# A change to a kernel

A Trainium2 kernel in Tile for eight cores. Each change is traced through the code before it is run; then its result is given, and at the end why.

## The inputs

From the reference program:

~~~python
D_MODEL = 2048
BATCH = 1
SEQ = 512
DEPTH = 1
CHUNK = 64
Q_BLOCK = 2 * CHUNK
MIX_WIDTH = D_MODEL
ATTN_WIDTH = MIX_WIDTH // 2
ATTN_HEADS = 8
ATTN_HEAD_DIM = ATTN_WIDTH // ATTN_HEADS
LRU_WIDTH = MIX_WIDTH - ATTN_WIDTH
LRU_BLOCKS = 8
LRU_BLOCK_DIM = LRU_WIDTH // LRU_BLOCKS
CONV_WIDTH = 4
LRU_C = 8.0
OFF_Q = 0
OFF_K = OFF_Q + ATTN_WIDTH
OFF_V = OFF_K + ATTN_WIDTH
OFF_F = OFF_V + ATTN_WIDTH
OFF_LX = OFF_F + ATTN_HEADS
OFF_LY = OFF_LX + LRU_WIDTH
IN_COLS = OFF_LY + LRU_WIDTH
PEER_HEADS = 8
PEER_N_KEYS = 128
PEER_N_EXPERTS = PEER_N_KEYS * PEER_N_KEYS
PEER_QUERY_DIM = 256
PEER_HALF = PEER_QUERY_DIM // 2
PEER_TOPK = 16
PEER_TOKEN_BLOCK = 128
N_ADA = 6
EPS = 1e-6
kernel_name = 'hymba_fox_rglru_peer_adaln'
_drawn_inputs = setup_float32
def setup_float32(seed: int = 0) -> dict:
    key = jax.random.key(0)
    ks = jax.random.split(key, 26)
    f32 = jnp.float32
    L, D = DEPTH, D_MODEL
    def nrm(k, shape, scale):
        return jax.random.normal(k, shape, f32) * scale
    a0 = jax.random.uniform(ks[12], (L, LRU_WIDTH), f32, 0.9, 0.999) ** (1.0 / LRU_C)
    return {
        'x': nrm(ks[0], (BATCH, SEQ, D), 1.0),
        'c': nrm(ks[1], (BATCH, D), 1.0),
        'w_ada': nrm(ks[2], (L, D, N_ADA * D), 0.5 * D ** -0.5),
        'b_ada': nrm(ks[3], (L, N_ADA * D), 0.01),
        'g_mix': 1.0 + nrm(ks[4], (L, D), 0.05),
        'w_in': nrm(ks[5], (L, D, IN_COLS), D ** -0.5),
        'b_f': jax.random.uniform(ks[6], (L, ATTN_HEADS), f32, 1.0, 4.0),
        'conv_w': nrm(ks[7], (L, CONV_WIDTH, LRU_WIDTH), CONV_WIDTH ** -0.5),
        'conv_b': nrm(ks[8], (L, LRU_WIDTH), 0.01),
        'lru_w_a': nrm(ks[9], (L, LRU_BLOCKS, LRU_BLOCK_DIM, LRU_BLOCK_DIM), LRU_BLOCK_DIM ** -0.5),
        'lru_b_a': nrm(ks[10], (L, LRU_WIDTH), 0.01),
        'lru_w_x': nrm(ks[11], (L, LRU_BLOCKS, LRU_BLOCK_DIM, LRU_BLOCK_DIM), LRU_BLOCK_DIM ** -0.5),
        'lru_b_x': nrm(ks[13], (L, LRU_WIDTH), 0.01),
        'lru_lambda': jnp.log(a0) - jnp.log1p(-a0),
        'g_attn_out': 1.0 + nrm(ks[14], (L, ATTN_WIDTH), 0.05),
        'g_lru_out': 1.0 + nrm(ks[15], (L, LRU_WIDTH), 0.05),
        'w_out': nrm(ks[16], (L, MIX_WIDTH, D), MIX_WIDTH ** -0.5),
        'g_ffn': 1.0 + nrm(ks[17], (L, D), 0.05),
        'peer_w_q': nrm(ks[18], (L, D, PEER_HEADS * PEER_QUERY_DIM), D ** -0.5),
        'peer_k1': nrm(ks[19], (L, PEER_HEADS, PEER_N_KEYS, PEER_HALF), PEER_HALF ** -0.5),
        'peer_k2': nrm(ks[20], (L, PEER_HEADS, PEER_N_KEYS, PEER_HALF), PEER_HALF ** -0.5),
        'peer_u': nrm(ks[21], (L, PEER_N_EXPERTS, D), D ** -0.5),
        'peer_v': nrm(ks[22], (L, PEER_N_EXPERTS, D), 1.0),
        'g_final': 1.0 + nrm(ks[23], (D,), 0.05),
    }
def setup_float32(seed=0):
    import zlib
    import numpy as np
    out = dict(_drawn_inputs(seed))
    spreads = {}
    factors = {'conv_b': 3.893,
     'lru_b_a': 39.652,
     'lru_b_x': 8.0,
     'g_attn_out': 2.847,
     'g_lru_out': 2.672}
    for name, (base, spread) in spreads.items():
        noise = np.random.default_rng([zlib.crc32(name.encode()), seed]).standard_normal(out[name].shape)
        drawn = base * np.exp(spread * noise) if base else spread * noise
        out[name] = __import__('jax').numpy.asarray(drawn.astype(out[name].dtype))
    for name, factor in factors.items():
        out[name] = (out[name] * factor).astype(out[name].dtype)
    return out
def setup_inputs():
    return {k: jnp.asarray(v).astype(jnp.bfloat16) for k, v in setup_float32(0).items()}
~~~

## The kernel

This version passes the check below. Parts that the changes do not touch are left out, as marked.

~~~python
import numpy as np
import concourse.bass as bass
import concourse.tile as tile
from concourse import mybir
F32 = mybir.dt.float32
BF = mybir.dt.bfloat16
U32 = mybir.dt.uint32
ALU = mybir.AluOpType
ACT = mybir.ActivationFunctionType
AX = mybir.AxisListType
GROUPS = [list(range(8))]
A8 = ("core_a", "core_b", "hbm")
EPS = 1e-6
NEG = -1.0e30
def input_shard_spec():
    return {
        "conv_w": (None, None, A8),
        "conv_b": (None, A8),
        "lru_w_a": (None, A8, None, None),
        "lru_b_a": (None, A8),
        "lru_w_x": (None, A8, None, None),
        "lru_b_x": (None, A8),
# ... lines 23 to 32 left out
def _consts():
    p = np.arange(128)
    ident = np.eye(128, dtype=np.float32)
    ones = np.ones((128, 128), np.float32)
    mask = np.where(p[None, :] <= p[:, None], 0.0, NEG).astype(np.float32)
    bs = (p[:, None] % 32 == p[None, :] % 32).astype(np.float32)
    return np.concatenate([ident, ones, mask, bs], 1)
def _consts_bf():
    import ml_dtypes
    p = np.arange(128)
    ident = np.eye(128)
    iota = np.tile(p[None, :], (128, 1)).astype(np.float64)
    m = np.arange(32)
    sela = (p[:, None] % 16 == m[None, :]).astype(np.float64)
    ones = np.ones((128, 32))
    tri = p[:, None] <= p[None, :]
    return np.concatenate([ident, iota, sela, ones, tri, np.ones((128, 128))], 1).astype(ml_dtypes.bfloat16)
def _band():
    import ml_dtypes
    x = np.arange(960)
    return (x[:, None] - 448 == np.arange(64)[None, :]).astype(ml_dtypes.bfloat16)
def kernel(tc, ins, outs):
# ... lines 55 to 57 left out
    V, S, G, P = nc.vector, nc.scalar, nc.gpsimd, nc.tensor
# ... lines 59 to 63 left out
    with ExitStack() as es:
        cp = es.enter_context(tc.sbuf_pool(name="const", bufs=1))
        blk = es.enter_context(tc.sbuf_pool(name="blk", bufs=13))
        big = es.enter_context(tc.sbuf_pool(name="big", bufs=1))
        es2 = ExitStack()
        wk = es2.enter_context(tc.sbuf_pool(name="wk", bufs=2))
# ... lines 70 to 72 left out
        def bank(shape=(128, 512), dt=F32):
            t = ps.tile(list(shape), dt, tag="b", name="pb")
            return t
        def blkt(shape, dt=BF):
            return blk.tile(shape, dt, tag="blk", name="blk")
        cf = cp.tile([128, 512], F32, name="cf")
        cb = cp.tile([128, 576], BF, name="cb")
        c_r = cp.tile([16, 128], BF, name="c_r")
# ... lines 81 to 84 left out
        identb, iotab, sela = cb[:, 0:128], cb[:, 128:256], cb[:, 256:288]
        onesb, trib, allb = cb[:, 288:320], cb[:, 320:448], cb[:, 448:576]
        wada_v = w_ada[0, :, :].rearrange("(k p) (j d) -> p k j d", p=128, j=6)
        def load_ada(j):
            t0 = blkt([128, 8, 256])
            t1 = blkt([128, 8, 256])
            for h, t in ((0, t0), (1, t1)):
                nc.sync.dma_start(out=t[:], in_=wada_v[:, 8 * h:8 * h + 8, j, bass.ds(pid * 256, 256)])
            return t0, t1
        def load_x(i):
            t = blkt([128, 2048])
            nc.sync.dma_start(out=t[:], in_=x[0, 128 * i:128 * i + 128, :])
            xt.append(t)
# ... lines 98 to 102 left out
        brow = cp.tile([1, 6, 256], BF, name="brow")
# ... lines 104 to 106 left out
        gmixr = cp.tile([1, 256], BF, name="gmixr")
# ... lines 108 to 111 left out
        win = big.tile([128, 16, 641], BF, name="win", tag="S1")
        w_in = ins["w_in"][0, :, :].rearrange("(k p) n -> p k n", p=128)
        def load_win(o, d, n):
            nc.sync.dma_start(out=win[:, :, d:d + n], in_=w_in[:, :, bass.ds(pid * n + o, n)])
        load_win(3080, 256, 128)
        def colload(name, src, n=1):
            t = cp.tile([128, n], BF, name=name + "_b")
            with nc.allow_non_contiguous_dma("small"):
                nc.sync.dma_start(out=t[:], in_=src)
            f = cp.tile([128, n], F32, name=name)
            G.tensor_copy(f[:], t[:])
            return f
        def vec(n):
            return ins[n][0, :].rearrange("(p o) -> p o", o=1)
        lam = colload("lam", vec("lru_lambda"))
        cw = colload("cw", ins["conv_w"][0, :, :].rearrange("i c -> c i"), 4)
        cbv = colload("cbv", vec("conv_b"))
        lba = colload("lba", vec("lru_b_a"))
        lbx = colload("lbx", vec("lru_b_x"))
        lwa = cp.tile([128, 128], BF, name="lwa")
        nc.sync.dma_start(out=lwa[:], in_=ins["lru_w_a"][0, 0, :, :])
        lwx = cp.tile([128, 128], BF, name="lwx")
        nc.sync.dma_start(out=lwx[:], in_=ins["lru_w_x"][0, 0, :, :])
        load_win(4104, 384, 128)
        load_win(2048, 512, 128)
        with nc.allow_non_contiguous_dma("f column"):
            load_win(3072, 640, 1)
        bf8 = cp.tile([1, 1], BF, name="bf8")
        nc.sync.dma_start(out=bf8[:], in_=ins["b_f"][0:1, bass.ds(pid, 1)])
        bf8f = cp.tile([1, 1], F32, name="bf8f")
        G.tensor_copy(bf8f[:], bf8[:])
        load_win(0, 0, 128)
        load_win(1024, 128, 128)
        gat = colload("gat", vec("g_attn_out"))
        glr = colload("glr", vec("g_lru_out"))
        R = big.tile([128, 6, 2048], BF, name="R")
        uT = []
        def load_u(e):
            nc.sync.dma_start(out=R[:, e % 4, :], in_=ins["peer_u"][0, 128 * e:128 * e + 128, :])
        def transpose_u(e, engines="AV"):
            ur = R[:, e % 4, :]
            ut = blkt([128, 16, 128])
            for h in range(2):
                pb = bank([128, 1024], BF)
                for k in range(8):
                    P.transpose(pb[:, 128 * k:128 * k + 128], ur[:, 1024 * h + 128 * k:1024 * h + 128 * k + 128], identb)
                (V.tensor_copy if engines[h] == "V" else S.copy)(ut[:, 8 * h:8 * h + 8, :].rearrange("p k e -> p (k e)"), pb[:])
            uT.append(ut)
        gffnr = cp.tile([1, 256], BF, name="gffnr")
        nc.sync.dma_start(out=gffnr[:], in_=ins["g_ffn"][0:1, bass.ds(pid * 256, 256)])
        for j in (2, 4, 3, 5):
            ada[j] = load_ada(j)
        wo = [blkt([128, 8, 256]) for _ in range(2)]
        for h in range(2):
            nc.sync.dma_start(out=wo[h][:], in_=ins["w_out"][0, :, :].rearrange("(k p) n -> p k n", p=128)[:, 8 * h:8 * h + 8, :])
        for e in range(4):
            load_u(e)
        xs = big.tile([128, 4, 256], BF, name="xs")
        nc.sync.dma_start(out=xs[:], in_=x[0, :, :].rearrange("(i p) d -> p i d", p=128)[:, :, bass.ds(pid * 256, 256)])
        wq = [R[:, 4 + h, :].rearrange("p (k n) -> p k n", k=8) for h in range(2)]
        for h in range(2):
            nc.sync.dma_start(out=wq[h], in_=ins["peer_w_q"][0, :, :].rearrange("(k p) n -> p k n", p=128)[:, 8 * h:8 * h + 8, :])
        kks = cp.tile([128, 2, 128], BF, name="kks")
        nc.sync.dma_start(out=kks[:, 0, :], in_=ins["peer_k1"][0, 0, :, :])
        nc.sync.dma_start(out=kks[:, 1, :], in_=ins["peer_k2"][0, 0, :, :])
        selt = cp.tile([128, 4, 64], BF, name="selt")
        nc.sync.dma_start(out=selt[:], in_=band_d[bass.ds(448 - pid * 64, 512), :].rearrange("(i p) t -> p i t", p=128))
        gfr = cp.tile([128, 512], BF, name="gfr")
        for q in range(4):
            nc.sync.dma_start(out=gfr[32 * q:32 * q + 32, :], in_=ins["g_final"][512 * q:512 * q + 512].rearrange("(o f) -> o f", o=1).to_broadcast([32, 512]))
        ms = tc.manual_schedule(engines={mybir.EngineType.PE, mybir.EngineType.Activation, mybir.EngineType.DVE})
        ms.__enter__()
        eps_c = cp.tile([128, 1], F32, name="eps_c")
        V.memset(eps_c[:], EPS)
        def rsqrt_mean(dst, src, n):
            S.activation(dst, src, ACT.Ln, scale=1.0 / n, bias=eps_c[:])
            S.activation(dst, dst, ACT.Exp, scale=-0.5)
        def hilo(src, w, name):
            t = wk.tile([128, 2, w], BF, name=name)
            V.tensor_copy(t[:, 0, :], src)
            V.tensor_sub(t[:, 1, :], src, t[:, 0, :])
            return t
        def spread(out, hl, i, rhs, start=True, stop=True):
            for b in range(2):
                P.matmul(out, lhsT=hl[:, b, i:i + 1].to_broadcast([128, 128]), rhs=rhs,
                         start=start and b == 0, stop=stop and b == 1)
        def allgather(dst, src, pat="R p f -> S p R f"):
            with tc.collective(replica_groups=GROUPS, shared_outs=[dst], sems=1) as cc:
                (rc,) = cc.sems
                inc = cc.remote_dma_broadcast_einops(dst, src, remote_sem=rc, repeat=pat)
                cc.wait_inc(rc, inc, acquire=[dst])
        def alltoall(dst, src, pat):
            with tc.collective(replica_groups=GROUPS, shared_outs=[dst], sems=1) as cc:
                (rc,) = cc.sems
                inc = cc.remote_dma_broadcast_einops(dst, src, remote_sem=rc, rearrange=pat)
                cc.wait_inc(rc, inc, acquire=[dst])
        pc0 = bank([128, 16], BF)
        P.transpose(pc0[:], c_r[:], identb[0:16, 0:16])
        scf = cp.tile([128, 16], F32, name="scf")
        sct = cp.tile([128, 16], F32, name="sct")
        scb = cp.tile([128, 16], BF, name="scb")
# ... lines 213 to 216 left out
        S.preload_act_table_set("natural_log_exp_and_others")
        def mod_mm(j):
            pm = bank([1, 256])
            for k in range(16):
                P.matmul(pm[:], lhsT=scb[:, k:k + 1], rhs=ada[j][k // 8][:, k % 8, :], start=(k == 0), stop=(k == 15))
            return pm
        def mod_scale(dst, pm, j, g):
            r = wk.tile([1, 256], F32, name="modrow")
            V.tensor_tensor(r[:], pm[:], brow[:, j, :], ALU.add)
            V.scalar_tensor_tensor(dst, r[:], 1.0, g, ALU.add, ALU.mult)
        def to_cols(g, j, name):
            pb = bank([128, 2, 8])
            for h in range(2):
                P.matmul(pb[:, h, :], lhsT=g[:, 256 * j + 128 * h:256 * j + 128 * h + 128], rhs=identf[0:8, 0:8],
                         start=True, stop=True)
            t = cp.tile([128, 16], F32, name=name)
            V.tensor_copy(t[:].rearrange("p (r h) -> p h r", h=2), pb[:])
            return t
        m1 = cp.tile([1, 512], F32, name="m1")
# ... lines 236 to 238 left out
        g1 = cp.tile([8, 512], F32, name="g1")
        allgather(g1[:], m1[:], "R p f -> S (R p) f")
        ssx = cp.tile([128, 4], F32, name="ssx")
        rsx = cp.tile([128, 4], F32, name="rsx")
        htt = big.tile([128, 16, 512], BF, name="htt", tag="S2")
        ht = [htt[:, k, :] for k in range(16)]
        def x_stat(i):
            junk = big.tile([128, 2048], BF, name="junk", tag="S3")
            r = rsx[:, i:i + 1]
            S.activation(junk[:], xt[i][:], ACT.Square, accum_out=ssx[:, i:i + 1])
            rsqrt_mean(r, ssx[:, i:i + 1], 2048)
            V.tensor_scalar(xt[i][:], xt[i][:], r, None, ALU.mult)
        def x_tr(i, engines):
            for h in range(2):
                pb = bank([128, 8, 128], BF)
                for k in range(8):
                    P.transpose(pb[:, k, :], xt[i][:, 1024 * h + 128 * k:1024 * h + 128 * k + 128], identb)
                (V.tensor_copy if engines[h] == "V" else S.copy)(htt[:, 8 * h:8 * h + 8, 128 * i:128 * i + 128], pb[:])
# ... lines 257 to 271 left out
        sp = cp.tile([128, 4], F32, name="sp")
# ... lines 273 to 279 left out
        hb = cp.tile([128, 2], F32, name="hb")
        V.tensor_scalar(hb[:, 0:1], lba[:], 0.5, None, ALU.mult)
        V.tensor_scalar(hb[:, 1:2], lbx[:], 0.5, None, ALU.mult)
        def proj(d):
            pb = bank()
            for k in range(16):
                P.matmul(pb[:], lhsT=win[:, k, d:d + 128], rhs=ht[k], start=(k == 0), stop=(k == 15))
            return pb
        def ftile(name):
            return tf.tile([128, 512], F32, name=name, tag="f")
        def htile(name):
            return th.tile([128, 512], BF, name=name, tag="h")
        msg = big.tile([128, 2, 520], BF, name="msg")
# ... lines 293 to 321 left out
        bfc = cp.tile([128, 1], F32, name="bfc")
        V.tensor_copy(bfc[:], bfb[:])
        vn = th.tile([128, 4, 128], BF, name="vn", tag="h")
        fc = wk.tile([128, 4], F32, name="fc", bufs=1)
# ... lines 326 to 331 left out
        fa = wk.tile([128, 4], F32, name="fa", bufs=1)
# ... lines 333 to 335 left out
        fm = wk.tile([128, 4], F32, name="fm", bufs=1)
        V.tensor_scalar(fm[:], fc[:], 0.0, None, ALU.min)
        nlf = wk.tile([128, 4], F32, name="nlf", bufs=1)
        V.tensor_sub(nlf[:], fa[:], fm[:])
        nls = wk.tile([128, 3], F32, name="nls", bufs=1)
# ... lines 341 to 352 left out
        pq = proj(0)
# ... lines 354 to 366 left out
        PT = [htile(f"PT{j}") for j in range(4)]
# ... lines 368 to 374 left out
        def softmax_a(i):
            n = 128 * (i + 1)
            pb = pl[i]
            lg = ftile("lg")
            if i:
                V.tensor_add(lg[:, 0:n - 128], pb[:, 0:n - 128], ncum[:, 0:n - 128])
            V.tensor_add(lg[:, n - 128:n], pb[:, n - 128:n], ncd[:, n - 128:n])
            mx = wk.tile([128, 4], F32, name="mx", bufs=4)
            V.reduce_max(mx[:, 0:1], lg[:, 0:n], axis=AX.X)
            V.tensor_scalar(mx[:, 1:2], mx[:, 0:1], -1.0, None, ALU.mult)
            pr = ftile("pr")
            S.activation(pr[:, 0:n], lg[:, 0:n], ACT.Exp, bias=mx[:, 1:2], accum_out=mx[:, 2:3])
            return pr, mx
        def softmax_b(i, pr, mx):
            n = 128 * (i + 1)
            V.reciprocal(mx[:, 3:4], mx[:, 2:3])
            p = htile("prb")
            V.tensor_scalar(p[:, 0:n], pr[:, 0:n], mx[:, 3:4], None, ALU.mult)
            pt = bank([128, 512], BF)
            for j in range(i + 1):
                P.transpose(pt[:, 128 * j:128 * j + 128], p[:, 128 * j:128 * j + 128], identb)
            for j in range(i + 1):
                S.copy(PT[j][:, 128 * i:128 * i + 128], pt[:, 128 * j:128 * j + 128])
        mga = cp.tile([1, 768], F32, name="mga")
        mrg = big.tile([128, 2, 8, 520], BF, name="mrg", tag="S3")
        def merge(u):
            po = bank([128, 256])
            for i in (2 * u, 2 * u + 1):
                for j in range(i + 1):
                    P.matmul(po[:, 128 * (i % 2):128 * (i % 2) + 128], lhsT=vn[:, j, :], rhs=PT[j][:, 128 * i:128 * i + 128],
                             start=(j == 0), stop=(j == i))
            V.tensor_scalar(msg[:, u, 0:256], po[:], gat[:], None, ALU.mult)
            sqa = th.tile([128, 256], BF, name="sqa", tag="h")
            S.activation(sqa[:], po[:], ACT.Square)
# ... lines 409 to 414 left out
            V.tensor_sub(msg[:, u, 516:520], pst[:], msg[:, u, 512:516])
            allgather(mrg[:, u], msg[:, u])
        m2 = cp.tile([1, 256], F32, name="m2")
        gcol = cp.tile([128, 6], F32, name="gcol")
        s0 = softmax_a(0)
        s1 = softmax_a(1)
        pm2 = mod_mm(2)
        softmax_b(0, *s0)
        softmax_b(1, *s1)
        merge(0)
        s2 = softmax_a(2)
        s3 = softmax_a(3)
        transpose_u(0, "VA")
        load_u(4)
        pm4 = mod_mm(4)
        softmax_b(2, *s2)
        V.tensor_tensor(mga[:, 0:256], pm2[:], brow[:, 2, :], ALU.add)
        softmax_b(3, *s3)
        mod_scale(mga[:, 256:512], pm4, 4, gffnr[:])
        merge(1)
        xsT = big.tile([128, 2, 512], BF, name="xsT")
        for h in range(2):
            pb = bank([128, 512], BF)
            for i in range(4):
                P.transpose(pb[:, 128 * i:128 * i + 128], xs[:, i, 128 * h:128 * h + 128], identb)
            S.copy(xsT[:, h, :], pb[:])
        es2.close()
        wk = es.enter_context(tc.sbuf_pool(name="wk2", bufs=2, reuse_waits="tile"))
        mid = big.tile([128, 10, 512], F32, name="mid", tag="S1")
        msg2 = big.tile([128, 2, 520], BF, name="msg2")
        x1n = big.tile([128, 4, 256], BF, name="x1n")
        sqx = wk.tile([128, 2, 512], BF, name="sqx", bufs=1)
        zr = big.tile([128, 2, 8, 520], BF, name="zr", tag="S2")
        g2 = cp.tile([8, 256], F32, name="g2")
        def halves(ap):
            return ap.rearrange("p (a t) -> p a t", a=2)
        def wout_stats(u):
            st = wk.tile([128, 4], F32, name="st")
            V.tensor_reduce(st[:], mrg[:, u, :, 512:520].rearrange("p r (t s) -> p s r t", t=2), axis=AX.XY, op=ALU.add)
            rsm = wk.tile([128, 4], F32, name="rsm")
            rsqrt_mean(rsm[:], st[:], 1024)
            return hilo(rsm[:], 4, "rsh")
        def wout_mm(u, h):
            pp = bank([128, 2, 256])
            for a in range(2):
                for r in range(8):
                    P.matmul(pp[:, a, :], lhsT=wo[a][:, r, 128 * h:128 * h + 128], rhs=mrg[:, u, r, 256 * a:256 * a + 256],
                             start=(r == 0), stop=(r == 7))
            return pp
        def wout_scale(u, rsh):
            pb = bank([128, 4, 128])
            for i in range(4):
                spread(pb[:, i, :], rsh, i, identb)
            S.copy(mid[:, 2 + u, :], pb[:].rearrange("p a t -> p (a t)"))
        def wout_post(u, h, pp):
            rsb = halves(mid[:, 2 + u, :])
            x1T = halves(mid[:, u, :])
            t = halves(mid[:, 4 + h, :])
            V.scalar_tensor_tensor(t, pp[:], gcol[:, h:h + 1], rsb, ALU.mult, ALU.mult)
            V.tensor_add(t[:, 0, :], t[:, 0, :], xsT[:, h, 256 * u:256 * u + 256])
            V.tensor_add(x1T[:, h, :], t[:, 0, :], t[:, 1, :])
            S.activation(sqx[:, h, 256 * u:256 * u + 256], x1T[:, h, :], ACT.Square)
            V.tensor_scalar(msg2[:, u, 256 * h:256 * h + 256], x1T[:, h, :], gcol[:, 2 + h:3 + h], None, ALU.mult)
        def wout_send(u):
            ps2 = bank([128, 2])
            for i in range(2):
                for h in range(2):
                    P.matmul(ps2[:, i:i + 1], lhsT=sqx[:, h, 256 * u + 128 * i:256 * u + 128 * i + 128], rhs=onesb[:, 0:1],
                             start=(h == 0), stop=(h == 1))
            V.tensor_copy(msg2[:, u, 512:514], ps2[:])
            V.tensor_sub(msg2[:, u, 514:516], ps2[:], msg2[:, u, 512:514])
            allgather(zr[:, u], msg2[:, u])
        def mod_cols(a, b):
            pgc = bank([128, 6])
            for j in range(a, b):
                P.matmul(pgc[:, j:j + 1], lhsT=mga[:, 128 * j:128 * j + 128], rhs=onesf[0:1, 0:1], start=True, stop=True)
            V.tensor_copy(gcol[:, a:b], pgc[:, a:b])
        rsh0 = wout_stats(0)
        ppa = wout_mm(0, 0)
        mod_cols(0, 4)
        wout_scale(0, rsh0)
        wout_post(0, 0, ppa)
        ppb = wout_mm(0, 1)
        pm3 = mod_mm(3)
        wout_post(0, 1, ppb)
        V.tensor_tensor(mga[:, 512:768], pm3[:], brow[:, 3, :], ALU.add)
        mod_cols(4, 6)
        for u in range(2):
            V.tensor_copy(msg2[:, u, 516:518], gcol[:, 4:6])
            V.tensor_sub(msg2[:, u, 518:520], gcol[:, 4:6], msg2[:, u, 516:518])
        wout_send(0)
        rsh1 = wout_stats(1)
        ppa = wout_mm(1, 0)
        wout_scale(1, rsh1)
        wout_post(1, 0, ppa)
        ppb = wout_mm(1, 1)
        transpose_u(1, "AA")
        load_u(5)
        pm5 = mod_mm(5)
        wout_post(1, 1, ppb)
        wout_send(1)
        kkT = cp.tile([128, 2, 128], BF, name="kkT")
        pkk = bank([128, 2, 128], BF)
        for h in range(2):
            P.transpose(pkk[:, h, :], kks[:, h, :], identb)
        S.copy(kkT[:], pkk[:])
        sh2 = cp.tile([128, 8, 2], F32, name="sh2")
        def x1_rows(u):
            for i in range(2):
                pb = bank([128, 256])
                for h in range(2):
                    P.transpose(pb[:, 128 * h:128 * h + 128], mid[:, u, 256 * h + 128 * i:256 * h + 128 * i + 128], identf)
                S.copy(x1n[:, 2 * u + i, :], pb[:])
        def h2v(k, u):
            return zr[:, u, k // 2, 256 * (k % 2):256 * (k % 2) + 256]
        qq = wk.tile([128, 2, 512], BF, name="qq", bufs=1)
        scs = []
        def h2_stats(u):
            st2 = wk.tile([128, 2], F32, name="st2")
            V.tensor_reduce(st2[:], zr[:, u, :, 512:516].rearrange("p r (t s) -> p s r t", t=2), axis=AX.XY, op=ALU.add)
            rs2 = wk.tile([128, 2], F32, name="rs2")
            rsqrt_mean(rs2[:], st2[:], 2048)
            rs2h = hilo(rs2[:], 2, "rs2h")
            if u == 0:
                V.tensor_add(sh2[:], zr[:, 0, :, 516:518], zr[:, 0, :, 518:520])
            return rs2h
        def h2_scale(u, rs2h):
            prs = bank([128, 256])
            for i in range(2):
                spread(prs[:, 128 * i:128 * i + 128], rs2h, i, identb)
            S.copy(mid[:, 6, 256 * u:256 * u + 256], prs[:])
        def h2_apply(u):
            for k in range(16):
                tmp = mid[:, 7 + k % 3, 256 * u:256 * u + 256]
                V.tensor_mul(tmp, h2v(k, u), mid[:, 6, 256 * u:256 * u + 256])
                if k % 8 == 7:
                    V.tensor_scalar(h2v(k, u), tmp, sh2[:, k // 2, k % 2:k % 2 + 1], None, ALU.add)
                else:
                    S.activation(h2v(k, u), tmp, ACT.Identity, bias=sh2[:, k // 2, k % 2:k % 2 + 1])
        def queries(u):
            pq = [bank([128, 256]) for _ in range(2)]
            for k in range(16):
                for h in range(2):
                    P.matmul(pq[h][:], lhsT=wq[k // 8][:, k % 8, 128 * h:128 * h + 128], rhs=h2v(k, u), start=(k == 0), stop=(k == 15))
            for h in range(2):
                V.tensor_copy(qq[:, h, 256 * u:256 * u + 256], pq[h][:])
            for i in (2 * u, 2 * u + 1):
                pb = bank([128, 2, 128])
                for h in range(2):
                    P.matmul(pb[:, h, :], lhsT=qq[:, h, 128 * i:128 * i + 128], rhs=kkT[:, h, :], start=True, stop=True)
                sc = wk.tile([128, 2, 128], F32, name="sc", bufs=4)
                S.copy(sc[:], pb[:])
                scs.append(sc)
        gta = big.tile([128, 16, 512], BF, name="gta", tag="S3")
        def score_mm(e, u):
            pb = bank([128, 256])
            for k in range(16):
                P.matmul(pb[:], lhsT=uT[e][:, k, :], rhs=h2v(k, u), start=(k == 0), stop=(k == 15))
            return pb
        def score_act(e, u, pb):
            S.activation(gta[:, e, 256 * u:256 * u + 256], pb[:], ACT.Gelu_apprx_tanh)
        def score(e, u):
            score_act(e, u, score_mm(e, u))
        iotai = iotab[:, 0:16]
        v16 = wk.tile([128, 4, 2, 16], F32, name="v16", bufs=1)
        i16 = wk.tile([128, 4, 2, 16], U32, name="i16", bufs=1)
        vs = wk.tile([128, 4, 16], F32, name="vs", bufs=1)
        ic = wk.tile([128, 4, 16], U32, name="ic", bufs=1)
        info = wk.tile([128, 3, 64], BF, name="info", bufs=1)
        nms = wk.tile([128, 4, 4], F32, name="nms", bufs=1)
        def topk(i):
            sc = scs[i]
            for h in range(2):
                tm = wk.tile([128, 128], F32, name="tm", bufs=1)
                V.max(v16[:, i, h, 0:8], sc[:, h, :])
                V.max_index(i16[:, i, h, 0:8], v16[:, i, h, 0:8], sc[:, h, :])
                V.match_replace(tm[:], v16[:, i, h, 0:8], sc[:, h, :], -3.0e38)
                V.max(v16[:, i, h, 8:16], tm[:])
                V.max_index(i16[:, i, h, 8:16], v16[:, i, h, 8:16], tm[:])
            cd = wk.tile([128, 16, 16], F32, name="cd", bufs=1)
            V.tensor_tensor(cd[:], v16[:, i, 0, :].unsqueeze(2).to_broadcast([128, 16, 16]),
                            v16[:, i, 1, :].unsqueeze(1).to_broadcast([128, 16, 16]), ALU.add)
            cdf = cd[:].rearrange("p a b -> p (a b)")
            tc2 = wk.tile([128, 256], F32, name="tc2", bufs=1)
            V.max(vs[:, i, 0:8], cdf)
            V.max_index(ic[:, i, 0:8], vs[:, i, 0:8], cdf)
            V.match_replace(tc2[:], vs[:, i, 0:8], cdf, -3.0e38)
            V.max(vs[:, i, 8:16], tc2[:])
            V.max_index(ic[:, i, 8:16], vs[:, i, 8:16], tc2[:])
            V.tensor_scalar(nms[:, i, 0:1], vs[:, i, 0:1], -1.0, None, ALU.mult)
            ifl = wk.tile([128, 2, 16], BF, name="ifl")
            V.tensor_copy(ifl[:], i16[:, i])
            au = wk.tile([128, 2, 16], U32, name="au")
            V.tensor_scalar(au[:, 0, :], ic[:, i, :], 4, None, ALU.logical_shift_right)
            V.tensor_scalar(au[:, 1, :], ic[:, i, :], 15, None, ALU.bitwise_and)
            af = wk.tile([128, 2, 16], BF, name="af")
            V.tensor_copy(af[:], au[:])
            oh = wk.tile([128, 2, 16, 16], BF, name="oh")
            for h in range(2):
                for k8 in range(2):
                    V.tensor_tensor(oh[:, h, :, 8 * k8:8 * k8 + 8], iotae[:, 0:16, :],
                                    af[:, h, 8 * k8:8 * k8 + 8].unsqueeze(1).to_broadcast([128, 16, 8]), ALU.is_equal)
            (G if i in (1, 2) else V).tensor_tensor(oh[:], oh[:], ifl[:].unsqueeze(3).to_broadcast([128, 2, 16, 16]), ALU.mult)
            sf = wk.tile([128, 2, 16], F32, name="sf")
            V.tensor_reduce(sf[:], oh[:].rearrange("p h a k -> p h k a"), axis=AX.X, op=ALU.add)
            V.tensor_copy(info[:, 0:2, 16 * i:16 * i + 16], sf[:])
        def topk_softmax():
            ew = wk.tile([128, 4, 16], F32, name="ew", bufs=1)
            for i in range(4):
                S.activation(ew[:, i, :], vs[:, i, :], ACT.Exp, bias=nms[:, i, 0:1], accum_out=nms[:, i, 1:2])
            V.reciprocal(nms[:, :, 2:3], nms[:, :, 1:2])
            V.tensor_tensor(info[:, 2, :].rearrange("p (i k) -> p i k", i=4), ew[:], nms[:, :, 2:3].to_broadcast([128, 4, 16]), ALU.mult)
        iotae = wk.tile([128, 128, 8], BF, name="iotae", bufs=1)
        x1r = wk.tile([128, 4, 256], BF, name="x1r", bufs=1)
        h2_scale(0, h2_stats(0))
        h2_apply(0)
        rs2h = h2_stats(1)
        V.tensor_tensor(m2[:], pm5[:], brow[:, 5, :], ALU.add)
        queries(0)
        h2_scale(1, rs2h)
        pb0 = score_mm(0, 0)
        transpose_u(2, "AA")
        load_u(6)
        pb1 = score_mm(1, 0)
        h2_apply(1)
        queries(1)
        score_act(0, 0, pb0)
        score_act(1, 0, pb1)
        transpose_u(3, "AA")
        load_u(7)
        V.tensor_copy(iotae[:], iotab.unsqueeze(2).to_broadcast([128, 128, 8]))
        topk(0)
        x1_rows(0)
        x1_rows(1)
        with tc.collective(replica_groups=GROUPS, shared_outs=[x1r[:], g2[:]], sems=2) as cc:
            ra, rg = cc.sems
            ia = cc.remote_dma_broadcast_einops(x1r[:].rearrange("p i f -> p (i f)"), x1n[:].rearrange("p i f -> p (i f)"),
                                                remote_sem=ra, rearrange="R (S p) f -> S (R p) f")
            ig = cc.remote_dma_broadcast_einops(g2[:], m2[:], remote_sem=rg, repeat="R p f -> S (R p) f")
            cc.wait_inc(ra, ia, acquire=[x1r[:]])
            cc.wait_inc(rg, ig, acquire=[g2[:]])
        W1 = big.tile([128, 10240], BF, name="W1", tag="S1")
        x1f = W1[:, 8192:10240].rearrange("p (i f) -> p i f", i=4)
        G.memset(x1f, 0.0)
        for r in range(8):
            nc.sync.dma_start(out=x1f[32 * (r // 2):32 * (r // 2) + 16, :, 256 * (r % 2):256 * (r % 2) + 256], in_=x1r[16 * r:16 * r + 16, :, :])
        ga2h = cp.tile([8, 256], BF, name="ga2h")
        G.tensor_copy(ga2h[:], g2[:])
        ga2b = big.tile([128, 2048], BF, name="ga2b")
        def ga2_bcast():
            for q in range(4):
                pb = bank()
                for h in range(2):
                    P.matmul(pb[:, 256 * h:256 * h + 256], lhsT=identb[0:8, 2 * q + h:2 * q + h + 1].to_broadcast([8, 128]), rhs=ga2h[:], start=True, stop=True)
                S.copy(ga2b[:, 512 * q:512 * q + 512], pb[:])
        inr = big.tile([128, 8, 192], BF, name="inr")
        def send_info():
            allgather(inr[:], info[:].rearrange("p a b -> p (a b)"))
        tT = []
        wsend = W1[:, 0:8192].rearrange("p (i t) -> p i t", t=64)
        inq = big.tile([128, 12, 8, 16], BF, name="inq")
        def own_tokens():
            V.tensor_copy(inq[:], inr[:].rearrange("p r (a k) -> p a r k", k=16))
            for a in range(3):
                pb = bank([128, 64])
                for i in range(4):
                    P.matmul(pb[:], lhsT=inq[:, 4 * a + i, :, :].rearrange("p r k -> p (r k)"), rhs=selt[:, i, :],
                             start=(i == 0), stop=(i == 3))
                t = wk.tile([128, 64], BF, name=f"tT{a}", bufs=1)
                V.tensor_copy(t[:], pb[:])
                tT.append(t)
        def weights(t8):
            o2 = wk.tile([128, 128, 8], BF, name="o2", bufs=2)
            o1 = wk.tile([128, 128, 8], BF, name="o1", bufs=2)
            tb = [tT[a][:, 8 * t8:8 * t8 + 8].unsqueeze(1).to_broadcast([128, 128, 8]) for a in range(3)]
            V.tensor_tensor(o1[:], iotae[:], tb[0], ALU.is_equal)
            V.tensor_tensor(o2[:], iotae[:], tb[1], ALU.is_equal)
            V.tensor_tensor(o2[:], o2[:], tb[2], ALU.mult)
            for g in range(2):
                pb = bank([128, 4, 128])
                for u in range(4):
                    P.matmul(pb[:, u, :], lhsT=o2[:, :, 4 * g + u], rhs=o1[:, :, 4 * g + u], start=True, stop=True)
                t4 = 2 * t8 + g
                S.copy(wsend[:, :, 4 * t4:4 * t4 + 4], pb[:].rearrange("p t i -> p i t"))
        if True:
            for e in range(2, 4):
                transpose_u(e + 2, "AA")
                load_u(e + 6)
                score(e, 0)
                topk(e - 1)
            for e in range(16):
                if e >= 2 and e + 4 < 16:
                    transpose_u(e + 4, "AA")
                    if e + 8 < 16:
                        load_u(e + 8)
                if e == 1:
                    topk(3)
                if e == 5:
                    topk_softmax()
                    send_info()
                if e == 9:
                    ga2_bcast()
                if e == 7:
                    own_tokens()
                if 8 <= e < 12:
                    for t8 in range(2 * (e - 8), 2 * (e - 7)):
                        weights(t8)
                if e >= 4:
                    score(e, 0)
                score(e, 1)
        wrc = R[:, 0:4, :].rearrange("p a (b i t) -> p (a b) i t", b=2, i=16)
        alltoall(R[:, 0:4, :].rearrange("p a (b f) -> p (a b) f", b=2), wsend.rearrange("p (s i) t -> p s (i t)", s=8),
                 "R p S f -> S p R f")
        for e0, e1 in ((0, 12), (12, 16)):
            for r in range(8):
                gs = gta[:, e0:e1, 64 * r:64 * r + 64]
                V.tensor_tensor(gs, gs, wrc[:, r, e0:e1, :], ALU.mult)
        vt = []
        for e in range(16):
# ... lines 734 to 737 left out
            else:
                t = wk.tile([128, 2048], BF, name="v15", bufs=1)[:]
            nc.sync.dma_start(out=t, in_=ins["peer_v"][0, 128 * e:128 * e + 128, :])
            vt.append(t)
        pcr = W1[:, 0:8192].rearrange("p (u f) -> p u f", u=4)
        def expert_out(i, w, hook=None):
            py = [bank() for _ in range(2)]
            last = i == 3 and w == 1
            c0 = 1024 * w
            def evac(q):
                c = c0 + 512 * q
                V.tensor_mul(pcr[:, i % 2, c:c + 512], py[q][:], ga2b[:, c:c + 512])
            def mm(e, q):
                P.matmul(py[q][:], lhsT=gta[:, e, 128 * i:128 * i + 128], rhs=vt[e][:, c0 + 512 * q:c0 + 512 * q + 512],
                         start=(e == 0), stop=(e == 15))
            def send(a, b):
                alltoall(pcr[:, 2 + i % 2, a:b], pcr[:, i % 2, a:b], "R (S p) f -> S (R p) f")
# ... lines 755 to 772 left out
        def finish_a(i):
# ... lines 774 to 778 left out
            xx = wk.tile([128, 512], F32, name="xx", bufs=1)
            jk = wk.tile([128, 512], BF, name="jk", bufs=1)
            fs = wk.tile([128, 4], F32, name="fs")
# ... lines 782 to 787 left out
        def finish_b(i):
# ... lines 789 to 793 left out
            fo = wk.tile([128, 512], BF, name="fo", bufs=1)
            V.tensor_scalar(fo[:, 0:320], xx[:, 0:320], fs[:, 2:3], None, ALU.mult)
            S.mul(fo[:, 320:512], xx[:, 320:512], fs[:, 2:3])
            fr = big.tile([128, 8, 512], BF, name="fr", tag="S2")
            with tc.collective(replica_groups=GROUPS, shared_outs=[fr[:]], sems=1) as cc:
                (rc,) = cc.sems
                inc = 0
                for q in range(4):
                    inc += cc.remote_dma_broadcast_einops(fr[32 * q:32 * q + 16], fo[32 * q:32 * q + 16, :], remote_sem=rc,
                                                          repeat="R p f -> S p R f")
                cc.wait_inc(rc, inc, acquire=[fr[:]])
            ov = out[0, 128 * i:128 * i + 128, :].rearrange("(r p) (q f) -> q p r f", p=16, q=4)
            for q in range(4):
# ... lines 807 to 817 left out
~~~

## The check

Each version is built for the chip and then run in the instruction-level simulator with its race detector on. The run must end, and the outputs must be finite and agree with the reference within bounds. A version can fail by a data race, a semaphore race, a deadlock, NaN or inf, wrong values, a read of memory that it has not written, or a refusal by the build. The simulator fills memory that was never written with NaN and refuses most reads of bytes that still belong to an earlier tile. Tile gives a tile its slot at its first write; tiles of one tag take their slots in the order in which the code first writes them, while other ready work may be reordered; a deadlock over slots is found when the kernel is built. The race detector takes semaphore waits and drains, with what follows from them, as order. Queue order serves between TensorE's matmuls and transposes, except in the row-tile case below; on another engine it does not order a compute instruction's write after an earlier compute instruction's read, whatever the distance. It also counts as data races, when nothing orders them, two engines on one PSUM bank and 32-partition quadrant, reads included; two matmuls from different row tiles of one tiling mode into one bank and quadrant; and two Pool instructions in which different Q7 cores both read or both write the same 16 partitions, the cores being counted from each operand's start partition. A wait on an engine's compute instruction covers its earlier compute instructions. Most reads of SBUF or PSUM bytes last written under another tensor's name are refused, padding included.

## Change 1, to the kernel above

~~~diff
--- before.py
+++ after.py
@@ -145,18 +145,40 @@
         gat = colload("gat", vec("g_attn_out"))
         glr = colload("glr", vec("g_lru_out"))
         R = big.tile([128, 6, 2048], BF, name="R")
-        uT = []
+        uT = {}
+        PEU = (0, 5, 13, 14, 15)
         def load_u(e):
-            nc.sync.dma_start(out=R[:, e % 4, :], in_=ins["peer_u"][0, 128 * e:128 * e + 128, :])
-        def transpose_u(e, engines="AV"):
+            if e >= 16:
+                return
+            src = ins["peer_u"][0, 128 * e:128 * e + 128, :]
+            if e in PEU:
+                nc.sync.dma_start(out=R[:, e % 4, :], in_=src)
+                return
+            for a in range(4):
+                nc.sync.dma_start(out=R[32 * a:32 * a + 32, e % 4, :].rearrange("p (g f) -> p g f", g=4),
+                                  in_=src[:, 512 * a:512 * a + 512].rearrange("(g i) f -> i g f", g=4))
+        def transpose_u(e, engines="AA"):
             ur = R[:, e % 4, :]
             ut = blkt([128, 16, 128])
-            for h in range(2):
-                pb = bank([128, 1024], BF)
-                for k in range(8):
-                    P.transpose(pb[:, 128 * k:128 * k + 128], ur[:, 1024 * h + 128 * k:1024 * h + 128 * k + 128], identb)
-                (V.tensor_copy if engines[h] == "V" else S.copy)(ut[:, 8 * h:8 * h + 8, :].rearrange("p k e -> p (k e)"), pb[:])
-            uT.append(ut)
+            uT[e] = ut
+            if e in PEU:
+                S.copy(ut[:].rearrange("p m (r j) -> p m r j", r=8), ur.rearrange("p (r m j) -> p m r j", r=8, m=16))
+                for h in range(2):
+                    pb = bank([128, 1024], BF)
+                    for k in range(8):
+                        P.transpose(pb[:, 128 * k:128 * k + 128], ut[:, 8 * h + k, :], identb)
+                    (V.tensor_copy if engines[h] == "V" else S.copy)(ut[:, 8 * h:8 * h + 8, :].rearrange("p k e -> p (k e)"), pb[:])
+                load_u(e + 4)
+        fills = [(e, g) for e in range(16) if e not in PEU for g in range(4)]
+        def fill(n):
+            for _ in range(n):
+                e, g = fills.pop(0)
+                if g == 0:
+                    transpose_u(e)
+                V.transpose(uT[e][:, :, 32 * g:32 * g + 32],
+                            R[:, e % 4, 512 * g:512 * g + 512].rearrange("p (r m j) -> p m r j", r=2, m=16))
+                if g == 3:
+                    load_u(e + 4)
         gffnr = cp.tile([1, 256], BF, name="gffnr")
         nc.sync.dma_start(out=gffnr[:], in_=ins["g_ffn"][0:1, bass.ds(pid * 256, 256)])
         for j in (2, 4, 3, 5):
@@ -170,7 +192,8 @@
         nc.sync.dma_start(out=xs[:], in_=x[0, :, :].rearrange("(i p) d -> p i d", p=128)[:, :, bass.ds(pid * 256, 256)])
         wq = [R[:, 4 + h, :].rearrange("p (k n) -> p k n", k=8) for h in range(2)]
         for h in range(2):
-            nc.sync.dma_start(out=wq[h], in_=ins["peer_w_q"][0, :, :].rearrange("(k p) n -> p k n", p=128)[:, 8 * h:8 * h + 8, :])
+            for r in range(8):
+                nc.sync.dma_start(out=wq[h][16 * r:16 * r + 16], in_=ins["peer_w_q"][0, :, :].rearrange("(r m j) n -> r j m n", r=8, m=16)[r, :, 8 * h:8 * h + 8, :])
         kks = cp.tile([128, 2, 128], BF, name="kks")
         nc.sync.dma_start(out=kks[:, 0, :], in_=ins["peer_k1"][0, 0, :, :])
         nc.sync.dma_start(out=kks[:, 1, :], in_=ins["peer_k2"][0, 0, :, :])
@@ -425,7 +448,6 @@
         s2 = softmax_a(2)
         s3 = softmax_a(3)
         transpose_u(0, "VA")
-        load_u(4)
         pm4 = mod_mm(4)
         softmax_b(2, *s2)
         V.tensor_tensor(mga[:, 0:256], pm2[:], brow[:, 2, :], ALU.add)
@@ -441,10 +463,12 @@
         es2.close()
         wk = es.enter_context(tc.sbuf_pool(name="wk2", bufs=2, reuse_waits="tile"))
         mid = big.tile([128, 10, 512], F32, name="mid", tag="S1")
-        msg2 = big.tile([128, 2, 520], BF, name="msg2")
+        msg2 = big.tile([128, 2, 2, 258], BF, name="msg2")
+        mst = wk.tile([128, 2, 4], BF, name="mst", bufs=1)
+        zst = wk.tile([128, 2, 8, 4], BF, name="zst", bufs=1)
         x1n = big.tile([128, 4, 256], BF, name="x1n")
         sqx = wk.tile([128, 2, 512], BF, name="sqx", bufs=1)
-        zr = big.tile([128, 2, 8, 520], BF, name="zr", tag="S2")
+        zr = big.tile([128, 2, 16, 258], BF, name="zr", tag="S2")
         g2 = cp.tile([8, 256], F32, name="g2")
         def halves(ap):
             return ap.rearrange("p (a t) -> p a t", a=2)
@@ -474,16 +498,30 @@
             V.tensor_add(t[:, 0, :], t[:, 0, :], xsT[:, h, 256 * u:256 * u + 256])
             V.tensor_add(x1T[:, h, :], t[:, 0, :], t[:, 1, :])
             S.activation(sqx[:, h, 256 * u:256 * u + 256], x1T[:, h, :], ACT.Square)
-            V.tensor_scalar(msg2[:, u, 256 * h:256 * h + 256], x1T[:, h, :], gcol[:, 2 + h:3 + h], None, ALU.mult)
-        def wout_send(u):
+            V.tensor_scalar(msg2[:, u, h, 0:256], x1T[:, h, :], gcol[:, 2 + h:3 + h], None, ALU.mult)
+        def wout_sums(u):
             ps2 = bank([128, 2])
             for i in range(2):
                 for h in range(2):
                     P.matmul(ps2[:, i:i + 1], lhsT=sqx[:, h, 256 * u + 128 * i:256 * u + 128 * i + 128], rhs=onesb[:, 0:1],
                              start=(h == 0), stop=(h == 1))
-            V.tensor_copy(msg2[:, u, 512:514], ps2[:])
-            V.tensor_sub(msg2[:, u, 514:516], ps2[:], msg2[:, u, 512:514])
-            allgather(zr[:, u], msg2[:, u])
+            V.tensor_copy(mst[:, u, 0:2], ps2[:])
+            V.tensor_sub(mst[:, u, 2:4], ps2[:], mst[:, u, 0:2])
+        def wout_tail(u, post):
+            n = 257 if u == 0 else 256
+            with tc.collective(replica_groups=GROUPS, shared_outs=[zst[:, u], zr[:, u]], sems=2) as cc:
+                ra, rb = cc.sems
+                inc = 0
+                for h in range(2):
+                    if h:
+                        post()
+                        wout_sums(u)
+                        ia = cc.remote_dma_broadcast_einops(zst[:, u], mst[:, u], remote_sem=ra, repeat="R p f -> S p R f")
+                    for a in range(8):
+                        inc += cc.remote_dma_broadcast_einops(zr[:, u, 8 * h + a, 0:n], msg2[16 * a:16 * a + 16, u, h, 0:n],
+                                                              remote_sem=rb, repeat="R p f -> S (R p) f")
+                cc.wait_inc(ra, ia, acquire=[zst[:, u]])
+                cc.wait_inc(rb, inc, acquire=[zr[:, u]])
         def mod_cols(a, b):
             pgc = bank([128, 6])
             for j in range(a, b):
@@ -493,32 +531,30 @@
         ppa = wout_mm(0, 0)
         mod_cols(0, 4)
         wout_scale(0, rsh0)
-        wout_post(0, 0, ppa)
+        pm3 = mod_mm(3)
         ppb = wout_mm(0, 1)
-        pm3 = mod_mm(3)
-        wout_post(0, 1, ppb)
+        fill(4)
         V.tensor_tensor(mga[:, 512:768], pm3[:], brow[:, 3, :], ALU.add)
         mod_cols(4, 6)
-        for u in range(2):
-            V.tensor_copy(msg2[:, u, 516:518], gcol[:, 4:6])
-            V.tensor_sub(msg2[:, u, 518:520], gcol[:, 4:6], msg2[:, u, 516:518])
-        wout_send(0)
+        V.tensor_copy(msg2[:, 0, :, 256:257], gcol[:, 4:6].unsqueeze(2))
+        wout_post(0, 0, ppa)
+        wout_tail(0, lambda: wout_post(0, 1, ppb))
         rsh1 = wout_stats(1)
         ppa = wout_mm(1, 0)
         wout_scale(1, rsh1)
+        ppb = wout_mm(1, 1)
+        fill(4)
         wout_post(1, 0, ppa)
-        ppb = wout_mm(1, 1)
-        transpose_u(1, "AA")
-        load_u(5)
         pm5 = mod_mm(5)
-        wout_post(1, 1, ppb)
-        wout_send(1)
+        wout_tail(1, lambda: wout_post(1, 1, ppb))
         kkT = cp.tile([128, 2, 128], BF, name="kkT")
         pkk = bank([128, 2, 128], BF)
         for h in range(2):
             P.transpose(pkk[:, h, :], kks[:, h, :], identb)
         S.copy(kkT[:], pkk[:])
-        sh2 = cp.tile([128, 8, 2], F32, name="sh2")
+        gbias = cp.tile([128, 16], F32, name="gbias")
+        qbias = cp.tile([128, 2], F32, name="qbias")
+        rs2b = wk.tile([128, 2, 256], BF, name="rs2b", bufs=1)
         def x1_rows(u):
             for i in range(2):
                 pb = bank([128, 256])
@@ -526,38 +562,41 @@
                     P.transpose(pb[:, 128 * h:128 * h + 128], mid[:, u, 256 * h + 128 * i:256 * h + 128 * i + 128], identf)
                 S.copy(x1n[:, 2 * u + i, :], pb[:])
         def h2v(k, u):
-            return zr[:, u, k // 2, 256 * (k % 2):256 * (k % 2) + 256]
+            return zr[:, u, k, 0:257 if u == 0 else 256]
         qq = wk.tile([128, 2, 512], BF, name="qq", bufs=1)
         scs = []
         def h2_stats(u):
             st2 = wk.tile([128, 2], F32, name="st2")
-            V.tensor_reduce(st2[:], zr[:, u, :, 512:516].rearrange("p r (t s) -> p s r t", t=2), axis=AX.XY, op=ALU.add)
+            V.tensor_reduce(st2[:], zst[:, u].rearrange("p r (t s) -> p s r t", t=2), axis=AX.XY, op=ALU.add)
             rs2 = wk.tile([128, 2], F32, name="rs2")
             rsqrt_mean(rs2[:], st2[:], 2048)
-            rs2h = hilo(rs2[:], 2, "rs2h")
-            if u == 0:
-                V.tensor_add(sh2[:], zr[:, 0, :, 516:518], zr[:, 0, :, 518:520])
-            return rs2h
+            return rs2
+        def h2_hilo(rs2):
+            return hilo(rs2[:], 2, "rs2h")
         def h2_scale(u, rs2h):
             prs = bank([128, 256])
             for i in range(2):
                 spread(prs[:, 128 * i:128 * i + 128], rs2h, i, identb)
-            S.copy(mid[:, 6, 256 * u:256 * u + 256], prs[:])
+            S.copy(rs2b[:, u, :], prs[:])
         def h2_apply(u):
-            for k in range(16):
-                tmp = mid[:, 7 + k % 3, 256 * u:256 * u + 256]
-                V.tensor_mul(tmp, h2v(k, u), mid[:, 6, 256 * u:256 * u + 256])
-                if k % 8 == 7:
-                    V.tensor_scalar(h2v(k, u), tmp, sh2[:, k // 2, k % 2:k % 2 + 1], None, ALU.add)
-                else:
-                    S.activation(h2v(k, u), tmp, ACT.Identity, bias=sh2[:, k // 2, k % 2:k % 2 + 1])
-        def queries(u):
-            pq = [bank([128, 256]) for _ in range(2)]
+            for g in range(4):
+                zg = zr[:, u, 4 * g:4 * g + 4, 0:256]
+                V.tensor_tensor(zg, zg, rs2b[:, u, :].unsqueeze(1).to_broadcast([128, 4, 256]), ALU.mult)
+        def queries_mm(u, hook=None):
+            n = 257 - u
+            pq = [bank([128, n]) for _ in range(2)]
             for k in range(16):
                 for h in range(2):
                     P.matmul(pq[h][:], lhsT=wq[k // 8][:, k % 8, 128 * h:128 * h + 128], rhs=h2v(k, u), start=(k == 0), stop=(k == 15))
+                if k == 9 and hook:
+                    hook()
+            return pq
+        def queries_out(u, pq):
             for h in range(2):
-                V.tensor_copy(qq[:, h, 256 * u:256 * u + 256], pq[h][:])
+                if u == 0:
+                    V.tensor_copy(qbias[:, h:h + 1], pq[h][:, 256:257])
+                V.tensor_scalar(qq[:, h, 256 * u:256 * u + 256], pq[h][:, 0:256], qbias[:, h:h + 1], None, ALU.add)
+        def keys(u):
             for i in (2 * u, 2 * u + 1):
                 pb = bank([128, 2, 128])
                 for h in range(2):
@@ -567,12 +606,14 @@
                 scs.append(sc)
         gta = big.tile([128, 16, 512], BF, name="gta", tag="S3")
         def score_mm(e, u):
-            pb = bank([128, 256])
+            pb = bank([128, 257 - u])
             for k in range(16):
                 P.matmul(pb[:], lhsT=uT[e][:, k, :], rhs=h2v(k, u), start=(k == 0), stop=(k == 15))
             return pb
         def score_act(e, u, pb):
-            S.activation(gta[:, e, 256 * u:256 * u + 256], pb[:], ACT.Gelu_apprx_tanh)
+            if u == 0:
+                S.copy(gbias[:, e:e + 1], pb[:, 256:257])
+            S.activation(gta[:, e, 256 * u:256 * u + 256], pb[:, 0:256], ACT.Gelu_apprx_tanh, bias=gbias[:, e:e + 1])
         def score(e, u):
             score_act(e, u, score_mm(e, u))
         iotai = iotab[:, 0:16]
@@ -626,24 +667,31 @@
             V.tensor_tensor(info[:, 2, :].rearrange("p (i k) -> p i k", i=4), ew[:], nms[:, :, 2:3].to_broadcast([128, 4, 16]), ALU.mult)
         iotae = wk.tile([128, 128, 8], BF, name="iotae", bufs=1)
         x1r = wk.tile([128, 4, 256], BF, name="x1r", bufs=1)
-        h2_scale(0, h2_stats(0))
+        r0 = h2_stats(0)
+        fill(1)
+        r0 = h2_hilo(r0)
+        h2_scale(0, r0)
+        V.tensor_tensor(m2[:], pm5[:], brow[:, 5, :], ALU.add)
+        fill(1)
         h2_apply(0)
-        rs2h = h2_stats(1)
-        V.tensor_tensor(m2[:], pm5[:], brow[:, 5, :], ALU.add)
-        queries(0)
-        h2_scale(1, rs2h)
+        r1 = h2_stats(1)
+        fill(1)
+        r1 = h2_hilo(r1)
+        pq0 = queries_mm(0, lambda: h2_scale(1, r1))
+        fill(1)
+        h2_apply(1)
+        queries_out(0, pq0)
         pb0 = score_mm(0, 0)
-        transpose_u(2, "AA")
-        load_u(6)
-        pb1 = score_mm(1, 0)
-        h2_apply(1)
-        queries(1)
+        keys(0)
+        pq1 = queries_mm(1)
+        queries_out(1, pq1)
         score_act(0, 0, pb0)
-        score_act(1, 0, pb1)
-        transpose_u(3, "AA")
-        load_u(7)
+        score(0, 1)
+        keys(1)
+        fill(2)
+        topk(0)
+        fill(2)
         V.tensor_copy(iotae[:], iotab.unsqueeze(2).to_broadcast([128, 128, 8]))
-        topk(0)
         x1_rows(0)
         x1_rows(1)
         with tc.collective(replica_groups=GROUPS, shared_outs=[x1r[:], g2[:]], sems=2) as cc:
@@ -697,30 +745,32 @@
                 t4 = 2 * t8 + g
                 S.copy(wsend[:, :, 4 * t4:4 * t4 + 4], pb[:].rearrange("p t i -> p i t"))
         if True:
-            for e in range(2, 4):
-                transpose_u(e + 2, "AA")
-                load_u(e + 6)
-                score(e, 0)
-                topk(e - 1)
-            for e in range(16):
-                if e >= 2 and e + 4 < 16:
-                    transpose_u(e + 4, "AA")
-                    if e + 8 < 16:
-                        load_u(e + 8)
+            for e in range(1, 16):
                 if e == 1:
+                    transpose_u(5)
+                    topk(1)
+                    fill(4)
+                if e == 2:
+                    topk(2)
+                    fill(4)
+                if e == 4:
                     topk(3)
-                if e == 5:
+                    fill(8)
+                if e == 6:
                     topk_softmax()
                     send_info()
-                if e == 9:
+                if e == 7:
+                    fill(8)
+                if e == 8:
+                    own_tokens()
                     ga2_bcast()
-                if e == 7:
-                    own_tokens()
-                if 8 <= e < 12:
-                    for t8 in range(2 * (e - 8), 2 * (e - 7)):
+                    fill(4)
+                if e in (10, 11, 12):
+                    transpose_u(e + 3)
+                if 9 <= e < 13:
+                    for t8 in range(2 * (e - 9), 2 * (e - 8)):
                         weights(t8)
-                if e >= 4:
-                    score(e, 0)
+                score(e, 0)
                 score(e, 1)
         wrc = R[:, 0:4, :].rearrange("p a (b i t) -> p (a b) i t", b=2, i=16)
         alltoall(R[:, 0:4, :].rearrange("p a (b f) -> p (a b) f", b=2), wsend.rearrange("p (s i) t -> p s (i t)", s=8),
~~~

### Trace

1. The hunks in order.
 - `load_u`/`transpose_u`/`fill`: new layout of `R[:, e % 4, :]`. Experts outside `PEU` go through `V.transpose`; experts in `PEU` go through `S.copy` plus PE transposes. `uT` becomes a dict on tag "blk".
 - `wq`: 16 DMAs with rows permuted as (r m j).
 - `load_u(4)` after `transpose_u(0)` is removed; the reload is now inside.
 - `msg2` becomes [128,2,2,258] and `zr` becomes [128,2,16,258] on S2. `mst` and `zst` are new in wk2.
 - `wout_send` is split into `wout_sums` and `wout_tail`: two semaphores, with sends per 16 partitions.
 - The tail order is changed and `fill` calls are added. `sh2` is replaced by `gbias`, `qbias` and `rs2b`.
 - `h2_*`, `queries_*`, `keys`, `score_mm`, `score_act`: column 256 carries the shift, and the bank width is 257.
 - The sequence around `topk(0)`, the `iotae` copy and `x1_rows` is reordered.
 - The expert loop is rescheduled.

2. Do the feature orders agree? The send is `zr[:, u, 8 * h + a, 0:n]` from `msg2[16 * a:16 * a + 16, u, h, 0:n]` with "R p f -> S (R p) f". Partition 16R+j of slot k=8h+a therefore holds feature 256R+128h+16a+j = 256R+16k+j. `wq` uses "(r m j) n -> r j m n" with r on partitions 16r..16r+15, which is feature 256r+16m+j. Its source [16,8,256] matches its destination [16,8,256]. These agree.

3. Does `uT` follow the same order? In the `PEU` case the copy puts `ur` column 256r+16m+j at `ut[:, m, 16r+j]`, and a transpose of `ut[:, m, :]` puts partition 16r+j against the expert. In the other case the load puts u[32g+i, 512a+f] at partition 32a+i, block g. The transposed 32 columns (r j) at m land on partition 32a+16r+j = 16(2a+r)+j, at expert column 32g+i, with feature 256(2a+r)+16m+j. Both cases match step 2. The Trainium skill's VectorE page gives the DVE transpose as independent 32x32 blocks, SBUF to SBUF, and that is how it is used here.

4. Do fills and reloads run out or come late? `fills` holds 11 experts times 4, so 44. The calls are 4 and 4 in the wout part, 1+1+1+1, 2+2, then 4, 4, 8, 8, 4 in the loop: 44. Expert 1 and then 2 fill in the wout part, 3 in the h2 part, 4 around `topk(0)`, 6 at e=1, 7 at e=2, 8 and 9 at e=4, 10 and 11 at e=7, 12 at e=8. Expert 5 is transposed at e=1, after its reload by expert 1's last fill. Expert 9 is loaded by `transpose_u(5)`, before its fill at e=4. Experts 13 to 15 are transposed at e=10..12. Every `score(e, 0)` follows its `uT[e]`, and indices of 16 and above return from `load_u`.

5. Can "blk" run out of its 13 slots? At `transpose_u(0)` the printed tiles still needed are at most eight ada tiles, two `wo` tiles and `ut0`, so 11. By the loop the ada and `wo` tiles are spent. The live `uT` peak is about 7 at e=1 (experts 1..6 plus slack). First writes run 0,1,2,3,4,5,6 and on, matching code order. No cycle appears.

6. PSUM: `bank([128, 257 - u])` is 1028 bytes of a 2 KiB bank. During `queries_mm(0, ...)` the hook adds one bank, so `pq0` (2) and `prs` (1) are live, and `pm5` has already been read by the `m2` add. Nothing accumulates in a shared bank there.

7. The shift column: `V.tensor_copy(msg2[:, 0, :, 256:257], gcol[:, 4:6].unsqueeze(2))` comes after `mod_cols(4, 6)` and before the sends with n=257. `h2_apply` scales only 0:256, so column 256 yields weight times shift. `qbias` and `gbias` are written at u=0 and read at u=0 and 1; `score_act(0, 0, pb0)` precedes `score(0, 1)`. For u=1 columns 256 and 257 of `zr` are unwritten, but `h2v(k, 1)` stops at 256. Rounding `rs2b` and the shift to bf16 costs about 2^-9 relative, on a result that was already bf16.

8. `wout_tail` semaphores: `ra` counts one broadcast and `ia` is set at h=1 before its wait. `rb` sums 16 sends into `inc`, waited once. `mst` is complete before its send because `wout_sums(u)` comes first. `sqx` for h=0 and h=1 is written by the two posts, the second inside the block. The sends at h=0 read `msg2[.., u, 0, ..]`, written by `wout_post(u, 0, ...)` earlier. These close on printed lines.

9. Space: wk2 grows by `mst` 16, `zst` 128 and `rs2b` 1024 bytes; S2 and `msg2` shrink by 144 and `gbias`/`qbias` add 8 over `sh2`. The net is about 1.0 KiB. The total cannot be formed, because const tiles and the pools of lines 70 to 72 are left out.

10. Who writes the bytes `topk(0)` reads? `sc = scs[0]` comes from `keys(0)`, which precedes it. `v16`, `i16`, `vs`, `ic`, `ifl`, `af` are written inside before use. The one-hot line is `V.tensor_tensor(oh[:, h, :, 8 * k8:8 * k8 + 8], iotae[:, 0:16, :], af[...]..., ALU.is_equal)`, so `iotae` is an input too.

11. Where is `iotae` first written? The tile is named by `iotae = wk.tile([128, 128, 8], BF, name="iotae", bufs=1)`, which writes nothing. The only write is `V.tensor_copy(iotae[:], iotab.unsqueeze(2).to_broadcast([128, 128, 8]))`. Before the change that line stood above `topk(0)`. After it the order reads `keys(1)`, `fill(2)`, `topk(0)`, `fill(2)`, and only then the copy. The diff keeps the copy as a context line and moves `topk(0)` above it.

12. Could the scheduler put the copy first? Both instructions are on DVE, under `manual_schedule` with DVE listed, so the code order stands. Dependency tracking would moreover take the copy as a write after that read. With h=0, k8=0 in `topk(0)`, `iotae[:, 0:16, :]` (128 elements per partition) has no earlier writer under that name. Since a tile gets its slot at its first write, it has no bytes of its own yet. `topk(1)` and later calls, and `weights`, come after the copy and are unaffected.

13. Would it show as something else first? Taken by itself, `is_equal` on old bytes that read as NaN would give 0 rather than NaN. But the check refuses most reads of unwritten or foreign bytes before values are compared.

14. Weighing: the layout permutation, fill counts, semaphores and banks close on their lines. The SBUF growth and instructions inside a collective block stay as lesser uncertainties. The read of `iotae` before its only write is certain on every schedule and ranks first. The forecast is a refusal for reading memory that this tile has not written.

Verdict before the run: it reads memory that it has not written, or goes out of bounds (chance of passing: 3 in 100).

### Result

The version read memory that it had not written, or went out of bounds.

~~~text
concourse.bass_interp.WorkerFailure: Worker process crashed during simulation: 1 (exit code 1), 2 (exit code 1), 3 (exit code 1), 4 (exit code 1), 5 (exit code 1), 6 (exit code 1), 7 (exit code 1), 8 (exit code 1)
Worker 1 raised RuntimeError: Attempt to read data for sbuf tensor iotae_1157 (id: 153) accessed memory that's potentially conflicting with
- hh_620 (line 312, id: 90)
(The other workers' errors are in this exception's `raised`, and on stderr.)
~~~

## Trying a fix

Steps 10 to 12 found it: `iotae_1157` in the message is the tile that `topk(0)` reads, and `hh_620` is the earlier tile conflicting with its still unwritten bytes. The repair must put the only `tensor_copy` into `iotae` above `topk(0)`.

~~~diff
--- before.py
+++ after.py
@@ -690,7 +690,7 @@
         keys(1)
         fill(2)
+        V.tensor_copy(iotae[:], iotab.unsqueeze(2).to_broadcast([128, 128, 8]))
         topk(0)
         fill(2)
-        V.tensor_copy(iotae[:], iotab.unsqueeze(2).to_broadcast([128, 128, 8]))
         x1_rows(0)
         x1_rows(1)
~~~

With the copy above `topk(0)`, `iotae` has its slot and its values before the first comparison reads it, and all later readers still follow. No tile, fill or semaphore count changes. What stays open is what the stop may have hidden: the rescheduled expert loop, the weights and the final stages, and races or values judged only in a completed run. The printed lines show no second fault there. Chance of passing: 85 in 100.

The patched version passed the check.

The run confirms that the patched order passes the whole check, so the stages that the forecast left open hold there too; the patched version was not run on a chip. The patch cures the fault, since the values that `topk(0)` compares against are now written first. It gives up only the place of the copy behind `topk(0)` and the second `fill(2)`. Moving `topk(0)` below the unmoved copy would also mend it.

## Why change 1 failed

The rule that decides the case is stated with the check: a tile gets its slot at its first write, and most reads of bytes that still belong to an earlier tile are refused, this one included. Before the change the copy stood directly above `topk(0)`, and that order protected the read.

A chip would be harmed too, by the code: leftover bytes would stand in for the index pattern, and the expert indices in `info` would be wrong. Not run.

The trace in hindsight. The forecast was right, and by the real cause. Steps 11 and 12 decided it, and both hold on the order of the code.

The peak of "about 7 at e=1" in step 5 is loose: experts 1 to 6 are live there, which is 6.

The fill total of 44, the growth of about 1.0 KiB (1168 - 144 + 8 = 1032 bytes before padding) and the 16 sends on `rb` recount correctly. Step 12's reading of `manual_schedule` as keeping code order was a guess, consistent with the message. Step 9 left the space total open because of left-out lines; the build finished, and the patched version keeps the same tiles. The patched version also keeps the instructions inside the collective block, `post()` and `wout_sums(u)`, that step 14 left uncertain, and it passed.

To carry over. When a reschedule moves a call above a write, list every tile that the call's body reads, including constants built elsewhere, and check that the bytes it reads are written above the new position.
